# A change to a kernel

A Trainium2 kernel in raw Bass. Each change is traced through the code before it is run; then its result is given, and at the end why.

## The inputs

From the reference program:

~~~python
D_MODEL = 2048
BATCH = 1
SEQ = 256
DEPTH = 2
CHUNK = 64
N_MIXERS = 3
EPS = 1e-6
DA_HEAD_DIM = 128
DA_HEADS = D_MODEL // (2 * DA_HEAD_DIM)
DA_VALUE_DIM = 2 * DA_HEAD_DIM
Q_BLOCK = 128
S5_GROUP = 16
S5_GROUPS = D_MODEL // S5_GROUP
S5_STATE = 64
S5_DT_MIN = 0.001
S5_DT_MAX = 0.1
RET_QK_DIM = 256
RET_HEADS = D_MODEL // RET_QK_DIM
RET_V_DIM = 2 * RET_QK_DIM
ROPE_BASE = 10000.0
D_FF = 4 * D_MODEL
N_A = (DEPTH + N_MIXERS - 1) // N_MIXERS
N_B = (DEPTH + N_MIXERS - 2) // N_MIXERS
N_C = DEPTH // N_MIXERS
F32 = jnp.float32
DEPTH_2 = 1
FOX_HEAD_DIM = 128
FOX_WIDTH = D_MODEL // 2
FOX_HEADS = FOX_WIDTH // FOX_HEAD_DIM
RWKV_HEAD_DIM = 64
RWKV_WIDTH = D_MODEL // 2
RWKV_HEADS = RWKV_WIDTH // RWKV_HEAD_DIM
DECAY_LORA = max(32, int(round(D_MODEL ** 0.5 * 1.8 / 32)) * 32)
AAA_LORA = max(32, int(round(D_MODEL ** 0.5 * 1.8 / 32)) * 32)
RMS_EPS = 1e-6
GN_EPS = 64e-5
L2_EPS = 1e-12
FOX_COLS = sum(FOX_SIZES)
RWKV_COLS = sum(RWKV_SIZES)
def setup_inputs(seed=0):
    out = dict(first_inputs(seed))
    for name, value in second_inputs(seed + 1).items():
        if name != "x":
            out[name + "_2"] = value
    return out
def setup_inputs(seed=0):
    import zlib
    import numpy as np
    out = dict(_drawn_inputs(seed))
    spreads = {}
    factors = {'a_subln': 3.411,
     'b_a_re': 64.0,
     'b_a_im': 30.12,
     'b_log_dt': 36.576,
     'b_b_re': 41.192,
     'b_b_im': 44.288,
     'b_c_re': 42.984,
     'b_c_im': 45.912,
     'fox_forget_bias_2': 21.92,
     'rwkv_w2_2': 4.965,
     'rwkv_a0_2': 5.784,
     'rwkv_r_k_2': 3.746,
     'rwkv_ln_w_2': 4.389,
     'rwkv_ln_b_2': 8.0}
    for name, (base, spread) in spreads.items():
        noise = np.random.default_rng([zlib.crc32(name.encode()), seed]).standard_normal(out[name].shape)
        drawn = base * np.exp(spread * noise) if base else spread * noise
        out[name] = __import__('jax').numpy.asarray(drawn.astype(out[name].dtype))
    for name, factor in factors.items():
        out[name] = (out[name] * factor).astype(out[name].dtype)
    return out
~~~

## The kernel

This version passes the check below. Parts that the changes do not touch are left out, as marked.

~~~python
import math
from contextlib import ExitStack
import concourse.bass as bass
from concourse import mybir
F32 = mybir.dt.float32
F32R = mybir.dt.float32r
ALU = mybir.AluOpType
ACT = mybir.ActivationFunctionType
AX = mybir.AxisListType.X
P = 128
S = 256
MT = S // P
D = 2048
KT = D // P
NW = 512
UK = 2
# ... lines 17 to 37 left out
R_HD = 64
R_HEADS = H1 // R_HD
R_PAIRS = R_HEADS // 2
# ... lines 41 to 45 left out
TC = 64
LEVELS = 5
# ... lines 48 to 60 left out
S5_N = S // S5_L
# ... lines 62 to 79 left out
    def mark(self, sem, ins, *name):
        self.passed += 1
        assert self.value[name] == self.passed, (name, self.passed, self.value[name])
        ins.then_inc(sem, 1)
# ... lines 84 to 126 left out
def rwkv_steps():
    pe, act, dve = [], [], [("one",)]
    for m in range(MT):
# ... lines 130 to 134 left out
        dve += [("ka", m), ("k'", m), ("b", m), ("sum", m, 0), ("sum", m, 1), ("bo0", m), ("bo1", m), ("bon", m)]
        dve += [("kkh", m), ("rh", m), ("bh", m), ("kh", m), ("bt", m), ("kt", m)]
        dve += [("zz", i) for i in range(MT)] * (m == 0)
    ends = [[("mu", m), ("nm", m), ("yc", m), ("y2", m), ("vs", m), ("bv", m), ("sr", m), ("yn", m), ("yw", m),
             ("yb", m), ("yv", m), ("ob", m)] for m in range(MT)]
    for m in range(MT):
        pe += [("A", m, j) for j in range(4)] + [("L", m), ("AV", m)]
        act += [("AV", m, e) for e in range(2)]
        dve += [("A", m, j, e) for j in range(4) for e in range(2)]
        dve += [(name, m, k) for k in range(2) for name in ("gi", "x0", "xi")] + [("xt", m, k) for k in range(2)]
        for lv in range(1, LEVELS + 2):
            for k in range(2):
# ... lines 147 to 161 stand in the diff
    return pe, act, dve
def s5_steps():
    pe, act, dve, pool = [], [("p", 0)], [], []
    for k in range(S5_B + 5):
        pe += [("u0", k), ("u", k)] * (k < S5_B) + [("g", k - 1)] * (1 <= k <= S5_B) + [("y", k - 4)] * (4 <= k < S5_B + 4)
        pe += [("h", (k - 6) // 2)] * (k >= 6 and k % 2 == 0)
        act += [("p", k + 1)] * (k + 1 < S5_B) + [("t", k), ("d", k)] * (k < S5_B) + [("n", k - 2)] * (2 <= k <= S5_B + 1)
        act += [("e", k - 4, 0), ("e", k - 4, 1)] * (4 <= k < S5_B + 4)
        if 2 <= k <= S5_B + 1:
            dve += [("z", k - 2, 0), ("z", k - 2, 1)]
        if 1 <= k <= S5_B:
            dve += [("rc", k - 1), ("rs", k - 1), ("v", k - 1, 0), ("v", k - 1, 1)]
# ... lines 174 to 189 left out
def build(nc, I, out):
    with ExitStack() as ctx:
# ... lines 192 to 217 left out
        xH = at("xt", 0, "xH", [P, KT, S], F32R)
        xL = at("xt", 16, "xL", [P, KT, S], F32R)
        hH = at("hid", 0, "hH", [P, KT, S], F32R)
        hL = at("hid", 16, "hL", [P, KT, S], F32R)
        xn = at("mix", 0, "xn", [P, MT, D])
        gain2 = at("mix", 16, "gain2", [P, D])
        qT = at("hid", 0, "qT", [P, KT, S])
        kT = at("hid", 16, "kT", [P, KT, S])
        va = at("mix", 0, "va", [P, MT, D])
        oa = at("mix", 16, "oa", [P, MT, D])
        ms = at("mix", 32, "ms", [P, 2, 2, S])
        pd = at("mix", 36, "pd", [P, 2, S])
# ... lines 230 to 245 left out
        FW = at("mix", 16, "FW", [P, S5_HP, 2, 5 * S5_C])
# ... lines 247 to 275 left out
        fq = at("mix", 0, "fq", [P, F_HEADS, S])
        fk = at("mix", 8, "fk", [P, F_HEADS, S])
# ... lines 278 to 280 left out
        fms = at("mix", 32, "fms", [P, 2, S])
        fpd = at("mix", 34, "fpd", [P, 2, S])
# ... lines 283 to 285 left out
        kr = at("hid", 8, "kr", [P, MT, H1])
        vr = at("hid", 16, "vr", [P, MT, H1])
        zb = at("hid", 24, "zb", [P, MT, H1])
        kkrT = [at("mix", 16 * m, f"kkrT{m}", [P, R_PAIRS, 2, P]) for m in range(MT)]
        bkT = [at("mix", 16 * m + 8, f"bkT{m}", [P, R_PAIRS, 2, P]) for m in range(MT)]
# ... lines 291 to 299 left out
        bt = [at("mix", 36, "bt0", [P, H1]), at("gain", 4, "bt1", [P, H1])]
        par = at("gain", 0, "par", [P, H1])
        tmp = at("gain", 4, "tmp", [P, H1])
        A4 = [at("xt", 8 + 16 * e, f"A4{e}", [P, 8, 4, TC]) for e in range(2)]
        XG = [at("stg", 4 * k, f"XG{k}", [P, 8, 2, TC]) for k in range(2)]
        QE = at("mix", 40, "QE", [P, R_HEADS, TC])
        QO = [at("hid", 4, "QO0", [P, R_HEADS, TC]), at("hid", 8, "QO1", [P, R_HEADS, TC])]
        AV = at("mix", 44, "AV", [P, R_HEADS, R_HD])
        nU = [at("mix", 32, "nU0", [P, H1]), at("hid", 0, "nU1", [P, H1])]
        nW = at("mix", 40, "nW", [P, H1])
        MM = at("mix", 44, "MM", [P, 2, R_PAIRS, R_HD])
        ST = at("gain", 0, "ST", [P, 2, R_PAIRS, R_HD])
        yy = [at("hid", 4, "yy0", [P, H1]), at("mix", 32, "yy1", [P, H1])]
# ... lines 313 to 321 left out
        gates_dram = nc.dram_tensor("gates_scratch", (2, S, D), F32, kind="Internal").ap()
        lT = at("low", 0, "lT", [LORA + 1, 2, S])
        nct = sb("nct", [F_HEADS, S])
        rsm = sb("rsm", [P, 10, R_HEADS])
        lamT = sb("lamT", [P, MT, R_PAIRS, 2])
# ... lines 327 to 329 left out
        eye64 = sb("eye64", [P, TC])
# ... lines 331 to 336 left out
        level = sb("level", [P, LEVELS + 2, P])
# ... lines 338 to 345 left out
        RPE, RACT, RDVE = Steps(rpe_names), Steps(ract_names), Steps(rdve_names)
# ... lines 347 to 377 left out
        acc = [[ctx.enter_context(nc.psum_tensor(f"acc{a}{m}", [P, NW], F32)) for m in range(MT)] for a in range(2)]
        tp = [ctx.enter_context(nc.psum_tensor(f"tp{b}", [P, 2, S], F32)) for b in range(2)]
        wk = [ctx.enter_context(nc.psum_tensor(f"wk{b}", [P, 2, S], F32)) for b in range(2)]
# ... lines 381 to 447 left out
        r_pe, r_act, r_dve = sem("r_pe"), sem("r_act"), sem("r_dve")
# ... lines 449 to 459 left out
        def _(sp):
# ... lines 461 to 471 left out
            def stream_mlp(w1, w2):
# ... lines 473 to 475 left out
                with sp.Fori(0, FB) as b:
# ... lines 477 to 479 left out
                    for c in range(4):
                        for j in range(UNITS):
                            rows = w2[bass.ds(b * D + j * UK * P, UK * P), c * NW:(c + 1) * NW]
# ... lines 483 to 549 left out
            for j in range(UNITS):
                rows = w[j * UK * P:(j + 1) * UK * P]
                sp.wait_ge(split_done, c0 * UNITS + j + 1)
                sp.dma_start(raw[:, j % RAW, :, 0:F_HEADS],
                             rows[:, 4 * H1:4 * H1 + F_HEADS].rearrange("(k p) n -> p k n", p=P)).then_inc(raw_in[j % RAW], 16)
                sp.dma_start(raw[:, j % RAW, :, F_HEADS:LC],
                             rows[:, 8 * H1 + F_HEADS:8 * H1 + LC].rearrange("(k p) n -> p k n", p=P)).then_inc(raw_in[j % RAW], 16)
# ... lines 557 to 572 left out
            sp.dma_start(out[0, P:S, 0:H1], xn[:, 1, 0:H1]).then_inc(out_done, 16)
# ... lines 574 to 576 left out
        def _(pool):
# ... lines 578 to 638 left out
            def s5_tables():
# ... lines 640 to 683 left out
                def squared():
                    nonlocal e0, flip
                    new = epow[:, flip]
# ... lines 687 to 699 left out
                for a in range(2):
                    for lvl in range(3):
                        w = 1 << lvl
                        sh = [P, 2, S5_PAIRS, w]
                        old, new = powr[:, a, :, :, 0:w], powr[:, a, :, :, w:2 * w]
# ... lines 705 to 737 left out
                four = lambda t: t.rearrange("p a (h l) -> p a h l", h=8)
                ta, tb = four(tmul[:, 0]), four(tmul[:, 1])
                for i in range(S5_PAIRS // 8):
# ... lines 741 to 752 left out
                    rows = slice(64 * g + 16 * e, 64 * g + 16 * e + 16)
                    src = k_dram.rearrange("h q (a g c) n -> g c (h q a) n", a=4, g=2)[g][:, :, 0:(S5_L - e) * S5_C]
                    pool.dma_start(Tt[rows, :, e * S5_C:], src).then_inc(toep_in, 16)
# ... lines 756 to 759 left out
                for q in range(QT):
                    h, cols = q // 2, slice((q % 2) * NW, (q % 2 + 1) * NW)
                    for m in range(MT):
                        pool.wait_ge(xn_done, MT * (QT * 2 + q) + m + 1)
                        rows = slice(64 * h + 32 * m, 64 * h + 32 * m + 32)
                        for e in range(S5_L):
                            pool.dma_start(U2[rows, e, cols], xn[e:P:S5_L, m, q * NW:(q + 1) * NW]).then_inc(u_in[q], 16)
# ... lines 767 to 790 left out
            def delta_parameters():
# ... lines 792 to 809 left out
                pool.wait_ge(r_pe, RPE["L", 0])
# ... lines 811 to 831 left out
        def _(pe):
            t = Tally()
            def product(c, fill, par, aH, aL, mid=None, first=None, n=NW, between=None, slots=SLOTS):
                pe.wait_ge(acc_free, fill * 2 + 2)
                for j in range(UNITS):
# ... lines 837 to 843 left out
                    for u in range(UK):
                        k = j * UK + u
                        for m in range(MT):
                            rows, bank = slice(m * P, m * P + P), acc[par][m][:, 0:n]
# ... lines 848 to 850 left out
                    for u in range(UK):
                        k = j * UK + u
                        for m in range(MT):
                            rows, bank = slice(m * P, m * P + P), acc[par][m][:, 0:n]
# ... lines 855 to 1123 left out
            def first_unit(j):
# ... lines 1125 to 1128 left out
                for u in range(UK):
                    k = GLU_FIRST[j] * UK + u
                    for m in range(MT):
                        rows = slice(m * P, m * P + P)
                        nc.tensor.matmul(banks[m], hH[:, k, rows], wH[:, j % SPLIT, u], start=k == 0, stop=False)
                        nc.tensor.matmul(banks[m], hL[:, k, rows], wH[:, j % SPLIT, u], start=False, stop=False)
                pe.wait_ge(split_done, c * UNITS + (j + 1 + RAW))
                for u in range(UK):
                    k = GLU_FIRST[j] * UK + u
                    for m in range(MT):
                        rows = slice(m * P, m * P + P)
                        last = nc.tensor.matmul(banks[m], hH[:, k, rows], wL[:, j % SPLIT, u], start=False, stop=k == KT - 1)
# ... lines 1141 to 1184 left out
            def running_sums():
# ... lines 1186 to 1188 left out
                nc.tensor.matmul(cbank[:, P:S], lf[:, 2, 0], ones[:], start=True, stop=False)
                FPE.mark(f_pe, nc.tensor.matmul(cbank[:, P:S], lf[:, 2, 1], tri[:], start=False, stop=True), "cum")
# ... lines 1191 to 1243 left out
            C = [tp[0], tp[1], wk[0], wk[1]]
            C = [b[:].rearrange("p a s -> p (a s)") for b in C]
            B = [acc[0][0], acc[0][1], acc[1][0], acc[1][1]]
            B = [b[:] for b in B] + C
            def wait(name_act=None, name_dve=None):
                if name_act:
                    pe.wait_ge(r_act, RACT[name_act])
                if name_dve:
                    pe.wait_ge(r_dve, RDVE[name_dve])
            def prep_lin(m):
                pe.wait_ge(r_low_in[m], 64)
                wait(name_dve=("one",))
                if m:
                    wait(("T", m - 1, 7))
# ... lines 1258 to 1263 left out
                RPE.mark(r_pe, last, "lin", m)
            def prep_cum(m):
                wait(name_dve=("sgL", m))
                wait(("siga", m))
# ... lines 1268 to 1273 left out
                RPE.mark(r_pe, last, "cum", m)
            def prep_tot(m):
                wait(("E3", m))
                for p in range(R_PAIRS):
                    last = nc.tensor.matmul(C[3][:, 2 * p:2 * p + 2], sg[m][:, p * P:p * P + P], tot[:], start=True, stop=True)
                RPE.mark(r_pe, last, "tot", m)
            def prep_turn(m, part):
                wait(("T", m, 3) if part else ("E3", m))
                pairs = ((kkh[m][:], "kkh"), (rr[:, m], "rh")) if part else ((E1[m][:], "bh"), (E2[m][:], "kh"))
                for i, (src, name) in enumerate(pairs):
                    wait(name_dve=(name, m))
                    for q in range(2):
                        if not part and i and q:
                            wait(("lam", m))
# ... lines 1288 to 1290 left out
                        RPE.mark(r_pe, last, "T", m, 4 * part + 2 * i + q)
# ... lines 1292 to 1309 left out
                for g in parts:
                    turn(t.group + g, [(src[:, m, (2 * g + k) * P:(2 * g + k + 1) * P], tp[g % 2][:, k, m * P:m * P + P])
                                       for k in range(2) for m in range(MT)])
            pe.wait_ge(r_act, RACT["T", 1, 7])
            pe.wait_ge(f_dve, FDVE["og", 1])
            turn_half(fo, range(2))
            pe.wait_ge(acc_free, 2 * t.fill + 4)
            half = [slice(0, TC), slice(TC, P)]
            quads = [(a, b) for a in range(2) for b in range(2)]
            heads = sorted(range(R_HEADS), key=lambda h: (h % 8, h))
            nat = lambda h: 2 * (h % 8) + h // 8
            head = lambda h: slice(nat(h) * R_HD, (nat(h) + 1) * R_HD)
            place = lambda p, c, lv: half[1 - c] if p % 2 and lv in (2, 4) else half[c]
# ... lines 1323 to 1330 stand in the diff
                    elif j == 3:
                        pe.wait_ge(group_free, t.group + 6)
                    b0 = (0, 2, 6, 4)[j]
                    for pp in range(2):
                        for v in range(2):
                            for e, c in quads:
                                p = 2 * j + pp
                                o = B[b0 + e][half[c], (2 * pp + v) * P:(2 * pp + v + 1) * P]
                                last = nc.tensor.matmul(o, bkT[m][half[e], p, v, half[c]], kkrT[m][half[e], p, :, half[c]],
                                                        start=True, stop=True)
                    RPE.mark(r_pe, last, "A", m, j)
                wait(name_dve=("A", m, 1, 1))
                for p in range(R_PAIRS):
                    for e, c in quads:
                        last = nc.tensor.matmul(B[2 * e][half[c], p * TC:(p + 1) * TC], kkrT[m][half[e], p, 0, half[c]],
                                                bkT[m][half[e], p, 0, half[c]], start=True, stop=True)
                RPE.mark(r_pe, last, "L", m)
                wait(name_dve=("A", m, 3, 1))
                for h in range(R_HEADS):
                    for c in range(2):
                        last = nc.tensor.matmul(B[6 + h // 8][half[c], (h % 8) * TC:(h % 8 + 1) * TC], A4[h // 8][half[c], h % 8, 2],
                                                vr[half[c], m, head(h)], start=True, stop=True)
                RPE.mark(r_pe, last, "AV", m)
                for lv in range(LEVELS + 1):
                    q = QO[m] if lv % 2 else QE
                    for k in range(2):
                        if lv:
                            wait(("H", m, lv, k, 1), ("Q", m, lv, k, 1))
                        else:
                            wait(("AV", m, 1) if k else None, ("xi", m, k))
                        if lv < LEVELS:
                            for p in range(8):
                                cols = slice((p // 2) * TC, (p // 2 + 1) * TC)
                                for c in range(2):
                                    r = place(p, c, lv)
                                    g = XG[k][r, p, 1] if lv else A4[k][r, p, 0]
                                    last = nc.tensor.matmul(B[2 * k + p % 2][place(p, c, lv + 1), cols], g, q[r, 8 * k + p],
                                                            start=True, stop=True)
                            RPE.mark(r_pe, last, "G", m, lv + 1, k)
                        for p in range(8):
                            for c in range(2):
                                r = place(p, c, lv)
                                if 0 < lv < LEVELS - 1:
                                    x, cols = XG[k][r, p], slice((p // 2) * P, (p // 2 + 1) * P)
                                else:
                                    x, cols = XG[k][r, p, 0] if lv else A4[k][r, p, 0], slice((p // 2) * TC, (p // 2 + 1) * TC)
                                last = nc.tensor.matmul(B[4 + 2 * k + p % 2][place(p, c, lv + 1), cols], q[r, 8 * k + p], x,
                                                        start=True, stop=True)
                        RPE.mark(r_pe, last, "H", m, lv + 1, k)
                wait(("H", m, LEVELS + 1, 1, 1))
                for name, b0 in (("U", 0), ("W", 2)):
                    for h in heads:
                        for c in range(2):
                            src = kkh[m][half[c], head(h)] if name == "U" else AV[half[c], h]
                            last = nc.tensor.matmul(B[b0 + nat(h) // 8][half[c], (nat(h) % 8) * TC:(nat(h) % 8 + 1) * TC],
                                                    XG[h // 8][half[c], h % 8, 0], src, start=True, stop=True)
# ... lines 1387 to 1426 stand in the diff
                        wait(name_dve=("S", m, 0))
                    for p in range(R_PAIRS):
                        for e in range(2):
# ... lines 1430 to 1436 stand in the diff
                                                    start=True, stop=True)
                    RPE.mark(r_pe, last, "O", m, c)
            t.group += 4
            pe.wait_ge(r_dve, RDVE["S", 1, 1])
            pe.wait_ge(group_free, t.group + 2)
            c0, f0, g0 = t.chunk, t.fill, t.group + 4
            def mixed_turn(c):
                pe.wait_ge(mix_done, 2 * c + 2)
                turn_stg(g0 + 2 * c, c % 2)
            for c in range(4):
                for j in range(UNITS):
                    par = j // HALF
# ... lines 1449 to 1460 left out
                    for u in range(UK):
                        k = j * UK + u
                        for m in range(MT):
                            rows, bank = slice(m * P, m * P + P), acc[par][m][:]
                            nc.tensor.matmul(bank, xH[:, k, rows], wH[:, j % SPLIT, u], start=k % 8 == 0, stop=False)
                            nc.tensor.matmul(bank, xL[:, k, rows], wH[:, j % SPLIT, u], start=False, stop=False)
                    pe.wait_ge(split_done, (c0 + c) * UNITS + (j + 1 + RAW))
                    for u in range(UK):
                        k = j * UK + u
                        for m in range(MT):
                            rows, bank = slice(m * P, m * P + P), acc[par][m][:]
                            last = nc.tensor.matmul(bank, xH[:, k, rows], wL[:, j % SPLIT, u], start=False, stop=k % 8 == 7)
# ... lines 1473 to 1483 left out
            def last_high(j, m):
                for u in range(UK):
                    k, rows = j * UK + u, slice(m * P, m * P + P)
                    nc.tensor.matmul(acc[1][m][:], hH[:, k, rows], wH[:, j % SPLIT, u], start=k == 0, stop=False)
                    nc.tensor.matmul(acc[1][m][:], hL[:, k, rows], wH[:, j % SPLIT, u], start=False, stop=False)
            def last_low(j, m):
                for u in range(UK):
                    k, rows = j * UK + u, slice(m * P, m * P + P)
                    last = nc.tensor.matmul(acc[1][m][:], hH[:, k, rows], wL[:, j % SPLIT, u], start=False, stop=k == KT - 1)
# ... lines 1493 to 1511 left out
        def _(act):
            t = Tally()
            def split(c, half, small=False, units=None):
                for j in units or range(half * HALF, half * HALF + HALF):
# ... lines 1516 to 1519 left out
                    nc.scalar.copy(wH[:, j % SPLIT, :, 0:n], raw[:, j % RAW, :, 0:n]).then_inc(high_done, 1)
# ... lines 1521 to 1564 left out
            def high(n, nh, bank, dst):
                act.wait_ge(group_done, n + 1)
                nc.scalar.copy(dst, tp[bank][:]).then_inc(group_high, 1)
# ... lines 1568 to 1672 left out
            def qk_turned(w, kind):
                for g in range(2):
# ... lines 1675 to 1677 left out
                    nc.scalar.copy(dst[:, k:k + 2], tp[g][:]).then_inc(group_free, 1)
# ... lines 1679 to 1697 left out
            def turned_probs(i):
# ... lines 1699 to 1702 left out
                nc.scalar.copy(pT[:, i % 2].rearrange("p k q -> p (k q)")[:, 0:nk], tp[i % 2][:, 0, 0:nk]).then_inc(group_free, 1)
# ... lines 1704 to 1710 left out
            def head_norm(j):
                four = slice(4 * j, 4 * j + 4)
# ... lines 1713 to 1782 left out
            nc.scalar.copy(rs4, tp[0][:, 0, 0:S5_L]).then_inc(rs_in, 1)
# ... lines 1784 to 1797 left out
            def turned_inputs(b):
# ... lines 1799 to 1801 left out
                SACT.mark(s_act, nc.scalar.copy(ut[:, b % 4].rearrange("p x n -> p (x n)"), acc[1][0][:, 0:4 * S5_N]), "t", b)
# ... lines 1803 to 1826 left out
            for k in range(S5_B + 5):
# ... lines 1828 to 1836 left out
                if k >= 6 and k % 2 == 0:
                    j = (k - 6) // 2
                    act.wait_ge(group_done, n0 + j + 1)
                    nc.scalar.copy(hH[:, j:j + 9:8].rearrange("p k (n s) -> p k s n", s=S5_L),
# ... lines 1841 to 1887 left out
            def small_out():
                act.wait_ge(f_pe, FPE["lT",])
                FACT.mark(f_act, nc.scalar.copy(lT[0:LORA], tp[0][0:LORA]), "lT")
                FACT.mark(f_act, nc.scalar.activation(nct[:], tp[1][0:F_HEADS, 0], ACT.Copy, scale=-1.0 / F_SCALE), "nc")
            def second_turned(c):
                if c < 4:
                    for g in range(2):
# ... lines 1895 to 1897 left out
                        nc.scalar.copy(dst[:, k:k + 2], tp[g][:]).then_inc(group_free, 1)
# ... lines 1899 to 1940 left out
            def fox_turned(i):
                nk = (i % 2 + 1) * P
                act.wait_ge(f_pe, FPE["ft", i])
                FACT.mark(f_act, nc.scalar.copy(fpT[:, i % 2].rearrange("p k q -> p (k q)")[:, 0:nk], tp[i % 2][:, 0, 0:nk]), "ft", i)
            def fox_out(i):
                h, qt = i // 2, i % 2
                act.wait_ge(f_pe, FPE["fv", i])
                FACT.mark(f_act, nc.scalar.copy(fo[:, qt, h * F_HD:(h + 1) * F_HD], tp[i % 2][:, 1, 0:F_HD]), "fv", i)
# ... lines 1949 to 1963 left out
            C = [tp[0], tp[1], wk[0], wk[1]]
            C = [b[:].rearrange("p a s -> p (a s)") for b in C]
            B = [acc[0][0], acc[0][1], acc[1][0], acc[1][1]]
            B = [b[:] for b in B] + C
            halves = [slice(0, NW), slice(NW, H1)]
            def factor(name, dst, bank, m):
                nc.scalar.activation(dst[:, halves[0]], C[bank], ACT.Exp, scale=NEG_DECAY)
                RACT.mark(r_act, nc.scalar.activation(dst[:, halves[1]], C[bank + 1], ACT.Exp, scale=NEG_DECAY), name, m)
            def prep_slot(p):
                if p == 2:
                    RACT.mark(r_act, nc.scalar.copy(decayR[:], decay[:]), "decay")
                if p == 5:
                    act.wait_ge(shift_out, 17)
                    for i in range(MT):
                        RACT.mark(r_act, nc.scalar.activation(zs[:, i], zb[:, i], ACT.Sigmoid), "sz", i)
# ... lines 1979 to 1981 left out
                if s == 1:
                    act.wait_ge(r_dve, RDVE["kks", m])
                    RACT.mark(r_act, nc.scalar.activation(rsm[:, 1], rsm[:, 0], ACT.Sqrt), "sqrt", m)
                    act.wait_ge(r_pe, RPE["lin", m])
# ... lines 1986 to 1988 left out
                    RACT.mark(r_act, nc.scalar.activation(sg[m][:, halves[1]], C[1], ACT.Sigmoid), "sigw", m)
                    act.wait_ge(r_act, RACT["sigw", m])
                    RACT.mark(r_act, nc.scalar.copy(sgH[m][:], sg[m][:]), "sgH", m)
                    nc.scalar.activation(sa[m][:, halves[0]], C[2], ACT.Sigmoid)
                    RACT.mark(r_act, nc.scalar.activation(sa[m][:, halves[1]], C[3], ACT.Sigmoid), "siga", m)
                if s == 3:
                    act.wait_ge(r_dve, RDVE["sum", m, 1])
                    RACT.mark(r_act, nc.scalar.activation(E2[m][:], E1[m][:], ACT.Exp, scale=-NEG_DECAY), "E2", m)
                    RACT.mark(r_act, nc.scalar.activation(E1[m][:], E1[m][:], ACT.Exp, scale=NEG_DECAY), "E1", m)
                    act.wait_ge(r_dve, RDVE["bon", m])
                    factor("E0", bt[m], 0, m)
                    factor("E3", par, 2, m)
                if s == 6:
                    act.wait_ge(r_pe, RPE["tot", m])
                    RACT.mark(r_act, nc.scalar.activation(lamT[:, m].rearrange("p a c -> p (a c)"), C[3][:, 0:2 * R_PAIRS], ACT.Exp), "lam", m)
                if s in (7, 9):
                    if s == 7:
                        act.wait_ge(r_dve, RDVE["bt", m])
                    for i in range(2 * s - 14, 2 * s - 10):
                        dst = (bkT if i < 4 else kkrT)[m][:, 4 * (i % 2):4 * (i % 2) + 4, (i // 2) % 2]
                        act.wait_ge(r_pe, RPE["T", m, i])
                        RACT.mark(r_act, nc.scalar.copy(dst, C[i % 4].rearrange("p (a t) -> p a t", a=4)), "T", m, i)
# ... lines 2011 to 2017 left out
            def end(m):
                act.wait_ge(r_dve, RDVE["vs", m])
                RACT.mark(r_act, nc.scalar.activation(rsm[:, 5], rsm[:, 4], ACT.Sqrt, bias=gn_eps, scale=1.0 / R_HD), "sd", m)
            for m in range(MT):
                act.wait_ge(r_pe, RPE["AV", m])
                for e in range(2):
                    RACT.mark(r_act, nc.scalar.copy(AV[:, 8 * e:8 * e + 8].rearrange("p a s -> p (a s)"), B[6 + e]), "AV", m, e)
                for lv in range(1, LEVELS + 2):
                    for k in range(2):
                        act.wait_ge(r_pe, RPE["H", m, lv, k])
                        for i in range(2):
                            x, b = XG[k].rearrange("p (a i) v t -> p a i v t", i=2)[:, :, i], B[4 + 2 * k + i]
                            if 1 < lv < LEVELS:
                                h = nc.scalar.copy(x.rearrange("p a v t -> p a (v t)"), b.rearrange("p (a w) -> p a w", a=4))
                            else:
                                h = nc.scalar.copy(x[:, :, 1 if lv == 1 else 0], b[:, 0:4 * TC].rearrange("p (a t) -> p a t", a=4))
                            RACT.mark(r_act, h, "H", m, lv, k, i)
                for name, dst, b0 in (("U", nU[m], 0), ("W", nW, 2)):
                    act.wait_ge(r_pe, RPE[name, m])
                    for q in range(2):
# ... lines 2038 to 2049 stand in the diff
                if c == 1:
                    act.wait_ge(r_dve, RDVE["yb", 1])
                if c >= 2:
                    act.wait_ge(mix_done, 2 * (c - 1))
                for g in range(2):
                    act.dma_start(gg[:, c % 2, g], gates[g][:, :, c * NW:(c + 1) * NW]).then_inc(gates_in[c % 2], 16)
            load_gates(0)
            split(t.chunk, 1, units=(4,))
            end(MT - 1)
            split(t.chunk, 1, units=(5, 6))
            high_half(8)
            split(t.chunk, 1, units=(7,))
            g0 = t.group
# ... lines 2063 to 2093 left out
            act.dma_start(out[0, P:S, H1:D], xn[:, 1, H1:D]).then_inc(out_done2, 16)
        @block.vector
        def _(dve):
            t = Tally()
            def split(c, half, small=False, units=None):
                for j in units or range(half * HALF, half * HALF + HALF):
# ... lines 2100 to 2274 left out
            lv = lamv[:].rearrange("p (a b) d -> p a b d", b=2)
            nc.vector.tensor_tensor(lamp[:], lv[:, :, 0], lv[:, :, 1], ALU.mult).then_inc(lam_step, 1)
# ... lines 2277 to 2292 left out
            def own(*name):
                dve.wait_ge(d_dve, DDVE[name])
            def masks(i):
# ... lines 2296 to 2298 left out
                if i >= 2:
                    own("prob", i - 2)
# ... lines 2301 to 2322 left out
            def head_norm(j):
                four = slice(4 * j, 4 * j + 4)
# ... lines 2325 to 2389 left out
            def factors():
                dve.wait_ge(s5_act, 4)
                sn, cs, mag = sv[:, 6], sv[:, 10], sv[:, 5]
# ... lines 2393 to 2427 left out
            def phases():
                dve.wait_ge(s5_turn, 1)
                for g in range(2):
                    half = slice(64 * g, 64 * g + 64)
                    src = wk[0][half].rearrange("p a s -> p (a s)")[:, 0:3 * P].rearrange("p (v s g) -> p v s g", v=3, g=2)
                    nc.vector.tensor_copy(srs[half], src[:, :, :, g]).then_inc(s5_back, 1)
            def turned_matrices(b, dst, sign):
                for g in range(2):
                    half = slice(64 * g, 64 * g + 64)
# ... lines 2437 to 2455 left out
            def powers(h, j):
# ... lines 2457 to 2464 left out
                old, new = [[FW[:, :, r, S5_C * i:S5_C * i + S5_C] for r in range(2)] for i in (j, j + 1)]
# ... lines 2466 to 2642 left out
            def shift_mix(n):
                c = 9 + n
                dst = (rr, kr, vr, zb)[n // 2]
# ... lines 2646 to 2701 left out
            C = [tp[0], tp[1], wk[0], wk[1]]
            C = [b[:].rearrange("p a s -> p (a s)") for b in C]
            B = [acc[0][0], acc[0][1], acc[1][0], acc[1][1]]
            B = [b[:] for b in B] + C
            hd = lambda t: t.rearrange("p (h n) -> p h n", n=R_HD)
            wide = lambda t: t.unsqueeze(2).broadcast_to([P, R_HEADS, R_HD])
            over = lambda t: t.unsqueeze(1).broadcast_to([P, 8, TC])
            eight = lambda b: b.rearrange("p (a t) -> p a t", a=8)
            TT = nc.vector.tensor_tensor
            def step(ins, *name):
                RDVE.mark(r_dve, ins, *name)
            def own(*name):
                dve.wait_ge(r_dve, RDVE[name])
            def normed_keys(m):
                if m:
                    dve.wait_ge(r_pe, RPE["T", m - 1, 7])
                kk = kkh[m]
                dve.wait_ge(r_par_in, 16 * (3 * m + 1))
                step(TT(kk[:], kr[:, m], par[:], ALU.mult), "kk0", m)
                own("kk0", m)
                step(TT(tmp[:], kk[:], kk[:], ALU.mult), "kk2", m)
                own("kk2", m)
                step(nc.vector.tensor_reduce(rsm[:, 0], hd(tmp[:]), AX, ALU.add), "kks", m)
            def keys_scaled(m):
                kk = kkh[m]
                dve.wait_ge(r_act, RACT["sqrt", m])
                step(nc.vector.tensor_scalar(rsm[:, 1], rsm[:, 1], L2_EPS, None, ALU.max), "kkm", m)
                own("kkm", m)
                step(nc.vector.reciprocal(rsm[:, 2], rsm[:, 1]), "kkr", m)
                own("kkr", m)
                step(TT(hd(kk[:]), hd(kk[:]), wide(rsm[:, 2]), ALU.mult), "kk", m)
                dve.wait_ge(r_act, RACT["sgH", m])
                step(TT(sgL[m][:], sg[m][:], sgH[m][:].bitcast(F32), ALU.subtract), "sgL", m)
            def keys_mixed(m):
                dve.wait_ge(r_act, RACT["siga", m])
                dve.wait_ge(r_par_in, 16 * (3 * m + 2))
                step(nc.vector.scalar_tensor_tensor(tmp[:], sa[m][:], -1.0, par[:], ALU.add, ALU.mult), "ka", m)
                own("ka", m)
                step(nc.vector.scalar_tensor_tensor(kr[:, m], tmp[:], 1.0, kr[:, m], ALU.add, ALU.mult), "k'", m)
                own("kk", m)
                step(TT(sa[m][:], kkh[m][:], sa[m][:], ALU.mult), "b", m)
            def running(m):
                dve.wait_ge(r_pe, RPE["cum", m])
                for q in range(2):
                    cols = slice(q * NW, (q + 1) * NW)
                    step(TT(E1[m][:, cols], C[q], sg[m][:, cols], ALU.add), "sum", m, q)
            def bonus(m):
                own("k'", m)
                step(TT(tmp[:], rr[:, m], kr[:, m], ALU.mult), "bo0", m)
                own("bo0", m)
                dve.wait_ge(r_par_in, 16 * (3 * m + 3))
                step(TT(tmp[:], tmp[:], par[:], ALU.mult), "bo1", m)
                own("bo1", m)
                step(nc.vector.tensor_reduce(rsm[:, 8 + m], hd(tmp[:]), AX, ALU.add), "bon", m)
            def decayed(m):
                dve.wait_ge(r_act, RACT["E3", m])
                step(TT(kkh[m][:], kkh[m][:], bt[m][:], ALU.mult), "kkh", m)
                step(TT(rr[:, m], rr[:, m], E1[m][:], ALU.mult), "rh", m)
                own("rh", m)
                step(TT(E1[m][:], sa[m][:], E2[m][:], ALU.mult), "bh", m)
            def prep_slot(p):
# ... lines 2763 to 2765 left out
                if p == 10:
                    for i in range(MT):
                        dve.wait_ge(r_act, RACT["sz", i])
                        step(TT(zb[:, i], zb[:, i], zs[:, i], ALU.mult), "zz", i)
# ... lines 2770 to 2783 left out
                if s == 5:
                    own("bh", m)
                    step(TT(E2[m][:], kr[:, m], E2[m][:], ALU.mult), "kh", m)
                if s == 6:
                    own("kkh", m)
                    step(TT(bt[m][:], sa[m][:], par[:], ALU.mult), "bt", m)
                    step(TT(kr[:, m], kr[:, m], par[:], ALU.mult), "kt", m)
# ... lines 2791 to 2794 left out
            own("kt", 1)
            nc.vector.memset(ST[:, 0], 0.0).then_inc(shift_mul, 1)
            def end_mean(m):
                y = yy[m]
                own("O", m, 1)
                step(nc.vector.tensor_reduce(rsm[:, 3], hd(y[:]), AX, ALU.add), "mu", m)
                own("mu", m)
                step(nc.vector.tensor_scalar(rsm[:, 3], rsm[:, 3], -1.0 / R_HD, None, ALU.mult), "nm", m)
            def end_centre(m):
                y = yy[m]
                own("nm", m)
                step(TT(hd(y[:]), hd(y[:]), wide(rsm[:, 3]), ALU.add), "yc", m)
            def end_square(m):
                y = yy[m]
                own("yc", m)
                step(TT(y2[:], y[:], y[:], ALU.mult), "y2", m)
            def end_sums(m):
                own("y2", m)
                step(nc.vector.tensor_reduce(rsm[:, 4], hd(y2[:]), AX, ALU.add), "vs", m)
            def end_gated(m):
                y = yy[m]
                own("vs", m)
                step(TT(hd(y2[:]), hd(vr[:, m]), wide(rsm[:, 8 + m]), ALU.mult), "bv", m)
                dve.wait_ge(r_act, RACT["sd", m])
                step(nc.vector.reciprocal(rsm[:, 7], rsm[:, 5]), "sr", m)
                own("sr", m)
                step(TT(hd(y[:]), hd(y[:]), wide(rsm[:, 7]), ALU.mult), "yn", m)
                dve.wait_ge(r_ln_in, 32)
                own("yn", m)
                step(TT(y[:], y[:], lnw[:], ALU.mult), "yw", m)
                own("yw", m)
                step(TT(y[:], y[:], lnb[:], ALU.add), "yb", m)
                own("yb", m)
                step(TT(y[:], y[:], y2[:], ALU.add), "yv", m)
                own("yv", m)
                step(TT(zb[:, m], zb[:, m], y[:], ALU.mult), "ob", m)
            low_half(0, range(2))
            for m in range(MT):
                for j in range(4):
# ... lines 2834 to 2837 left out
                    dve.wait_ge(r_pe, RPE["A", m, j])
                    b0 = (0, 2, 6, 4)[j]
                    for e in range(2):
                        dst = A4[e][:, 2 * j:2 * j + 2].rearrange("p a (v w) t -> p (a v) w t", v=2)
                        step(TT(dst, B[b0 + e].rearrange("p (a w t) -> p a w t", a=4, w=2),
                                mask2[:, :, 0:TC].unsqueeze(1).broadcast_to([P, 4, 2, TC]), ALU.mult), "A", m, j, e)
                dve.wait_ge(r_pe, RPE["L", m])
# ... lines 2845 to 2847 left out
                for k in range(2):
                    h8 = slice(8 * k, 8 * k + 8)
                    own("A", m, 3, k)
                    step(TT(A4[k][:, :, 0], A4[k][:, :, 0], over(eye64[:]), ALU.add), "gi", m, k)
                    step(TT(QE[:, h8], eight(B[2 * k]), over(level[:, 0, 0:TC]), ALU.mult), "x0", m, k)
                    own("x0", m, k)
                    step(TT(QE[:, h8], QE[:, h8], over(eye64[:]), ALU.add), "xi", m, k)
                for k in range(2):
                    own("gi", m, k)
                    step(TT(XG[k][:, :, 0], A4[k][:, :, 0], over(level[:, 1, 0:TC]), ALU.mult), "xt", m, k)
                for lv in range(1, LEVELS + 1):
                    for k in range(2):
                        q = (QO[m] if lv % 2 else QE)[:, 8 * k:8 * k + 8].rearrange("p (a i) t -> p a i t", i=2)
                        by = level[:, lv + 1, 0:TC].unsqueeze(1).broadcast_to([P, 4, TC])
                        dve.wait_ge(r_pe, RPE["G", m, lv, k])
# ... lines 2863 to 2878 stand in the diff
                        own("S", m, 0)
                    if c or m:
                        dve.wait_ge(r_pe, RPE["O", m, 0] if c else RPE["O", m - 1, 1])
# ... lines 2882 to 2895 stand in the diff
            end_mean(1)
            end_centre(1)
            end_square(1)
            end_sums(1)
            end_gated(1)
            low_half(8, range(2))
            split(t.chunk, 1, units=(4,))
            low_half(8, range(2, 4))
            t.high += 4
            t.group += 4
            c0, f0, h0 = t.chunk, t.fill, t.high
            def mixed_low(c):
                for g in range(2):
                    k = 4 * c + 2 * g
                    low(h0 + 2 * c + g, g, hH[:, k:k + 2], hL[:, k:k + 2])
            def gated(c, g):
                dve.wait_ge(unit_used, (c0 + c) * UNITS + ((g + 1) * HALF + SPLIT))
                dve.wait_ge(gates_in[c % 2], 32 * (c // 2 + 1))
                for m in range(MT):
                    v = gg[:, c % 2, g, m]
                    TT(v, v, acc[g][m][:], ALU.mult).then_inc(acc_free, 1)
            def mixed(c):
# ... lines 2918 to 2921 left out
                for m in range(MT):
                    TT(stg[:, c % 2, m], gg[:, c % 2, 0, m], gg[:, c % 2, 1, m], ALU.add).then_inc(mix_done, 1)
# ... lines 2924 to 2964 left out
def kernel(**inputs):
# ... lines 2966 to 2975 left out
    out = nc.dram_tensor("out_0_dram", (1, S, D), F32, kind="ExternalOutput").ap()
# ... lines 2977 to 2979 left out
~~~

## The check

Each version is built for the chip and then run in the instruction-level simulator with its race detector on. The run must end, and the outputs must be finite and agree with the reference within bounds. A version can fail by a data race, a semaphore race, a deadlock, NaN or inf, wrong values, a read of memory that it has not written, or a refusal by the build. The simulator fills memory that was never written with NaN and refuses most reads of bytes that still belong to an earlier tile.

## Change 1, to the kernel above

~~~diff
--- before.py
+++ after.py
@@ -147,15 +147,16 @@
                 pe += [("G", m, lv, k)] if lv <= LEVELS else []
                 pe += [("H", m, lv, k)]
                 dve += [("Q", m, lv, k, i) for i in range(2)] if lv <= LEVELS else []
+                dve += [("put", m, lv)] if k and lv < LEVELS else []
                 act += [("H", m, lv, k, i) for i in range(2)]
         if m:
             dve += ends[0]
-        pe += [("U", m), ("W", m), ("M", m), ("R", m), ("N", m), ("Y", m), ("S", m, 0), ("O", m, 0), ("S", m, 1), ("O", m, 1)]
+        pe += [("U", m), ("W", m), ("MR", m), ("NY", m), ("S", m, 0), ("O", m, 0), ("S", m, 1), ("O", m, 1)]
         act += [(name, m, q) for name in "UW" for q in range(2)] + [("sd", 0)] * m
-        act += [(name, m, q) for name in "MY" for q in range(2)]
-        dve += [("R", m, c) for c in range(2)]
+        act += [(name, m, q) for name in "MY" for q in range(4)]
+        dve += [("R", m, q) for q in range(4)]
         for c in range(2):
-            dve += [("sl", m, c), ("sn", m, c), ("S", m, c)]
+            dve += [("sl", m, c), ("sn", m, c, 0), ("sn", m, c, 1), ("S", m, c)]
         dve += [("O", m, e) for e in range(2)]
     act += [("sd", 1)]
     dve += ends[1]
@@ -1323,8 +1324,8 @@
             for m in range(MT):
                 for j in range(4):
                     if m:
-                        if j == 2:
-                            wait(("Y", m - 1, 1))
+                        if j in (1, 2):
+                            wait(("Y", m - 1, 2 * j - 1))
                         wait(name_dve=("O", m - 1, 1) if j == 3 else ("S", m - 1, 1))
                     elif j == 2:
                         turn_half(fo, range(2, 4))
@@ -1387,40 +1388,34 @@
                     RPE.mark(r_pe, last, name, m)
                 wait(("U", m, 1))
                 for p in range(R_PAIRS):
-                    for c, e in quads:
+                    for e, c in quads:
                         cols = slice(p * P + 64 * e, p * P + 64 * e + 64)
-                        last = nc.tensor.matmul(B[c][half[e], p * TC:(p + 1) * TC], nU[m][half[c], cols], bt[m][half[c], cols],
-                                                start=True, stop=True)
-                RPE.mark(r_pe, last, "M", m)
-                for p in range(R_PAIRS):
-                    for c, e in quads:
-                        cols = slice(p * P + 64 * e, p * P + 64 * e + 64)
-                        last = nc.tensor.matmul(B[4 + c][half[e], p * TC:(p + 1) * TC], nU[m][half[c], cols], A4[e][half[c], p, 1],
-                                                start=True, stop=True)
-                RPE.mark(r_pe, last, "R", m)
+                        o = B[4 * c + p // 4][half[e], (p % 4) * P:(p % 4 + 1) * P]
+                        u = nU[m][half[c], cols]
+                        if e:
+                            nc.tensor.matmul(o[:, 0:TC], u, bt[m][half[c], cols], start=True, stop=True)
+                            last = nc.tensor.matmul(o[:, TC:P], u, A4[e][half[c], p, 1], start=True, stop=True)
+                        else:
+                            last = nc.tensor.matmul(o, u, A4[e][half[c], p, 0:2], start=True, stop=True)
+                RPE.mark(r_pe, last, "MR", m)
                 wait(("W", m, 1))
                 for p in range(R_PAIRS):
-                    for c, e in quads:
+                    for e in range(2):
                         cols = slice(p * P + 64 * e, p * P + 64 * e + 64)
-                        nc.tensor.matmul(B[2 + c][half[e], p * TC:(p + 1) * TC], kr[half[c], m, cols], vr[half[c], m, cols],
-                                         start=True, stop=False)
-                    for c, e in quads:
-                        cols = slice(p * P + 64 * e, p * P + 64 * e + 64)
-                        last = nc.tensor.matmul(B[2 + c][half[e], p * TC:(p + 1) * TC], bt[m][half[c], cols], nW[half[c], cols],
-                                                start=False, stop=True)
-                RPE.mark(r_pe, last, "N", m)
-                for h in heads:
-                    cols = slice((nat(h) % 8) * TC, (nat(h) % 8 + 1) * TC)
-                    for c in range(2):
-                        nc.tensor.matmul(B[6 + nat(h) // 8][half[c], cols], A4[h // 8][half[c], h % 8, 1], nW[half[c], head(h)],
-                                         start=True, stop=False)
-                    for c in range(2):
-                        last = nc.tensor.matmul(B[6 + nat(h) // 8][half[c], cols], A4[h // 8][half[c], h % 8, 3], vr[half[c], m, head(h)],
-                                                start=False, stop=True)
-                RPE.mark(r_pe, last, "Y", m)
+                        for c in range(2):
+                            o = B[(2, 6)[c] + e][:, p * TC:(p + 1) * TC]
+                            four = A4[e][half[c]].rearrange("q a v t -> q (a v t)")[:, 4 * p * TC:]
+                            v = vr[half[c], m, cols]
+                            if e and p == R_PAIRS - 1:
+                                nc.tensor.matmul(o[0:TC], A4[e][half[c], p, 3], v, start=True, stop=False)
+                                nc.tensor.matmul(o[TC:P], kr[half[c], m, cols], v, start=True, stop=False)
+                            else:
+                                nc.tensor.matmul(o, four[:, (2 + e) * TC:(4 + e) * TC], v, start=True, stop=False)
+                            last = nc.tensor.matmul(o, four[:, e * TC:(2 + e) * TC], nW[half[c], cols], start=False, stop=True)
+                RPE.mark(r_pe, last, "NY", m)
                 for c in range(2):
                     if c == 0:
-                        wait(("M", m, 1))
+                        wait(("M", m, 1), ("R", m, 1))
                         if m:
                             wait(name_dve=("S", m - 1, 1))
                     else:
@@ -1430,7 +1425,7 @@
                             last = nc.tensor.matmul(B[c][half[e], p * TC:(p + 1) * TC], MM[half[e], c, p], ST[half[e], c, p],
                                                     start=True, stop=True)
                     RPE.mark(r_pe, last, "S", m, c)
-                    wait(name_dve=("R", m, 1))
+                    wait(("M", m, 3), ("R", m, 3))
                     for p in range(R_PAIRS):
                         for e in range(2):
                             last = nc.tensor.matmul(B[4 + e][half[c], p * TC:(p + 1) * TC], kkrT[m][half[e], p, 1, half[c]], ST[half[e], c, p],
@@ -2038,12 +2033,17 @@
                         RACT.mark(r_act, nc.scalar.mul(dst[:, q * NW:(q + 1) * NW], B[b0 + q], -1.0), name, m, q)
                 if m:
                     end(m - 1)
-                act.wait_ge(r_pe, RPE["M", m])
+                act.wait_ge(r_pe, RPE["MR", m])
                 for c in range(2):
-                    RACT.mark(r_act, nc.scalar.copy(MM[:, c].rearrange("p a s -> p (a s)"), B[c]), "M", m, c)
-                act.wait_ge(r_pe, RPE["Y", m])
-                for q in range(2):
-                    RACT.mark(r_act, nc.scalar.copy(yy[m][:, q * NW:(q + 1) * NW], B[6 + q]), "Y", m, q)
+                    for q in range(2):
+                        both = B[4 * c + q].rearrange("p (a v s) -> p a v s", a=4, v=2)
+                        RACT.mark(r_act, nc.scalar.copy(MM[:, c, 4 * q:4 * q + 4], both[:, :, 0]), "M", m, 2 * c + q)
+                act.wait_ge(r_pe, RPE["NY", m])
+                for c in range(2):
+                    for e in range(2):
+                        y = yy[m][c * TC:(c + 1) * TC].rearrange("p (a e s) -> p a e s", e=2, s=R_HD)[:, :, e]
+                        b = B[(2, 6)[c] + e][(1 - e) * TC:(2 - e) * TC].rearrange("p (a s) -> p a s", a=8)
+                        RACT.mark(r_act, nc.scalar.copy(y, b), "Y", m, 2 * c + e)
             for b in range(2):
                 act.wait_ge(gate_out[b], 64)
             def load_gates(c):
@@ -2863,16 +2863,23 @@
                         for i in range(2):
                             g = B[2 * k + i][:, 0:4 * TC].rearrange("p (a t) -> p a t", a=4)
                             step(TT(q[:, :, i], g, by, ALU.mult), "Q", m, lv, k, i)
+                        if k and lv < LEVELS:
+                            by_head = (kr[:, m] if lv in (1, 4) else bt[m][:]).rearrange("p (a e s) -> p a e s", e=2, s=R_HD)
+                            dst, of = ((A4[0][:, :, 2], by_head[:, :, 0]), (A4[1][:, :, 2], by_head[:, :, 1]),
+                                       (A4[0][:, :, 0], by_head[:, :, 0]), (A4[1][:, 1:8, 0], by_head[:, 0:7, 1]))[lv - 1]
+                            step(nc.vector.tensor_copy(dst, of), "put", m, lv)
                 if m:
                     end_mean(0)
                     end_centre(0)
                     end_square(0)
                     end_sums(0)
                     end_gated(0)
-                dve.wait_ge(r_pe, RPE["R", m])
+                dve.wait_ge(r_pe, RPE["MR", m])
                 for c in range(2):
-                    dst = kkrT[m][:, :, 1, c * TC:(c + 1) * TC]
-                    step(TT(dst, dst, eight(B[4 + c]), ALU.add), "R", m, c)
+                    for q in range(2):
+                        dst = kkrT[m][:, 4 * q:4 * q + 4, 1, c * TC:(c + 1) * TC]
+                        both = B[4 * c + q].rearrange("p (a v s) -> p a v s", a=4, v=2)
+                        step(TT(dst, dst, both[:, :, 1], ALU.add), "R", m, 2 * c + q)
                 for c in range(2):
                     new = ST[:, 1 - c]
                     if c:
@@ -2882,14 +2889,16 @@
                     else:
                         dve.wait_ge(shift_mul, 17)
                     step(TT(new, ST[:, c], lamT[:, m, :, c:c + 1].broadcast_to([P, R_PAIRS, R_HD]), ALU.mult), "sl", m, c)
-                    dve.wait_ge(r_pe, RPE["N", m])
+                    dve.wait_ge(r_pe, RPE["NY", m])
                     own("sl", m, c)
-                    step(TT(new, new, eight(B[2 + c]), ALU.add), "sn", m, c)
+                    for e in range(2):
+                        rows = slice(e * TC, (e + 1) * TC)
+                        step(TT(new[rows], new[rows], eight(B[(2, 6)[c] + e])[rows], ALU.add), "sn", m, c, e)
                     dve.wait_ge(r_pe, RPE["S", m, c])
-                    own("sn", m, c)
+                    own("sn", m, c, 1)
                     step(TT(new, new, eight(B[c]), ALU.add), "S", m, c)
                 dve.wait_ge(r_pe, RPE["O", m, 1])
-                dve.wait_ge(r_act, RACT["Y", m, 1])
+                dve.wait_ge(r_act, RACT["Y", m, 3])
                 for e in range(2):
                     dst = yy[m][:].rearrange("p (a e s) -> p a e s", e=2, s=R_HD)[:, :, e]
                     step(TT(dst, dst, eight(B[4 + e]), ALU.add), "O", m, e)
~~~

### Trace

1. The diff, hunk by hunk.
 - `rwkv_steps`: adds `("put", m, lv)`; merges M and R into `MR`, N and Y into `NY`; M, Y and R get four marks each, and `sn` gets two per c.
 - PE, `A` of m=1: the Y wait now stands at j=1 and j=2.
 - PE products: `MR` into B[0], B[1], B[4], B[5]; `NY` into B[2], B[3], B[6], B[7]; changed waits before S and O.
 - ACT: four M copies into `MM`, four Y copies into `yy[m]`.
 - DVE: `put` copies of `kr` and `bt` into A4 slots 0 and 2; R by bank; `sn` by row half; the O wait on `("Y", m, 3)`.

2. Step tables. `mark` asserts program order.
 - DVE: at lv=1..4 with k=1, `put` follows Q(lv,1,1) in both table and code. lv=5 has none on either side. R is marked 0..3 as `2 * c + q`, then sl, sn 0, sn 1, S per c.
 - ACT: M 0..3, then Y 0..3.
 - PE: U, W, MR, NY, S0, O0, S1, O1.
 All agree. The printed lines keep no wait on a deleted name; the left-out lines cannot be examined.

3. What do the A4 slots hold? In `A`, v picks b or k and w picks kk or r, so slot 0 = b·kk, 1 = b·r, 2 = k·kk, 3 = k·r.
 - lv=1: kr's even heads go to A4[0] slot 2.
 - lv=2: bt's odd heads go to A4[1] slot 2.
 - lv=3: bt's even heads go to A4[0] slot 0.
 - lv=4: kr's odd heads 0..6 go to A4[1] slot 0 of places 1..7.
 A4[0] is then bt, bR, kt, kR. A4[1] at p has bR, bt, kR in slots 1, 2, 3, and kt of p is in slot 0 of p+1. Shapes are [128, 8, 64], or [128, 7, 64] at lv=4, on both sides.

4. Does a `put` overwrite a live slot? Slot 2 is last read by the AV matmuls. At lv=1 DVE has passed `dve.wait_ge(r_pe, RPE["G", m, lv, k])` with k=1, and G(1,1) follows AV on PE. Slot 0 is read as `A4[k][r, p, 0]` by G and H of PE's lv=0, and by DVE's `xt`. PE issues H(m,1,1) before G(m,3,1), the wait ahead of the lv=3 put; the Trainium skill's tensor-engine page states that MATMULs complete in program order. `xt` precedes PE's level-1 reads, which wait for Q marks behind it on r_dve. The overwrites are ordered.

5. Are the sources of `put` finished and live? `own("kt", 1)` stands ahead of the loop and covers `bt` and `kt` of both m. kr covers hid 8..16 KiB: kr[:, 0] is 8..12 and kr[:, 1] is 12..16. QO[1] is at hid 8, so it overwrites only kr[:, 0], in m=1 behind G(1,1,0), which follows NY of m=0. bt0 at mix 36..40 touches neither nU0 (32..36) nor QE (40..44); bt1 at gain 4..8 is clear of ST at 0..4.

6. Does PE see the puts? At lv=5 it waits for `("Q", m, 5, k, 1)`. Q(m,5,..) is marked after put(m,4), so that r_dve count includes all four puts. MR and NY come later.

7. MR values. For p=0, c=0, e=0: `o` is B[0][0:64, 0:128], the left operand nU is 64 by 64, and the right `A4[0][half[0], 0, 0:2]` is bt then bR: columns 0:64 are M and 64:128 are R. For e=1 two matmuls use bt and slot 1. At p=7, c=1 the bank is B[5], columns 384:512, within 512. ACT places `both[:, :, 0]` in MM[:, c, 4q:4q+4], DVE adds `both[:, :, 1]` into kkrT at the same p. Row tile c=0 writes banks 0 and 1, c=1 banks 4 and 5, so two row tiles never meet in one bank. U's copies were waited for by `("U", m, 1)`, and B[4], B[5] were freed by `("H", m, LEVELS + 1, 1, 1)`.

8. NY values. e=0: columns 2·64:4·64 are kt, kR against v, then bt, bR against nW; rows 0:64 are state, 64:128 output. e=1: 3·64:5·64 are kR_p and kt_p; then bR, bt; rows 0:64 are output, 64:128 state. At p=6 the slice ends in slot 0 of place 7. At p=7, where it would leave the tile, the split branch reads slot 3 and `kr`. Place 0's slot 0 in A4[1] is never used in `NY`.

9. Accumulation in NY. Each start/stop pair is issued back to back. The next p's start clears bits bank-wide but not data, and earlier pairs are closed. At the p=7 split, two starts cover quadrants 0-1 and 2-3 separately, and the full-height accumulating matmul finds all bits set. c=0 goes to B[2+e], c=1 to B[6+e], again one row tile per bank. `("W", m, 1)` frees B[2], B[3].

10. Readers of NY. ACT takes rows `(1 - e) * TC`, the output half, into yy rows of c, head columns 2p+e. DVE takes rows `e * TC`, the state half, matching ST[half[e]]. Both may read one bank together, in different quadrants, which the Trainium skill's PSUM page reports as clean. yy0 shares QO0's bytes and yy1 nU0's; their PE readers precede NY.

11. Readers of MR. After MR, ACT copies B[0], B[1], B[4], B[5] over all partitions while DVE reads the same banks in the same order, with no order between them. Is that a conflict? Columns are disjoint and both are reads, so no byte depends on order. The Trainium skill's PSUM page does say that ScalarE and VectorE reads of one bank × quadrant collide on silicon. In the old code ACT read banks 0, 1 and DVE 4, 5. Whether the check's detector counts two reads is not settled by the printed lines; this stays open as the main risk.

12. Reuse of banks. S writes B[0], B[1] after M 1 and R 1, O writes B[4], B[5] after M 3 and R 3. For m=1, A j=0 and j=1 wait for S(0,1), covering sn; j=1 adds Y(0,1) for B[2], B[3]; j=2 waits Y(0,3) for B[6], B[7]; j=3 waits O(0,1). MM overwrites AV only after MR, behind W.

13. After the loop, could the gate product write acc[1] = B[2], B[3] while ACT still copies Y of m=1? `RDVE["S", 1, 1]` does not cover Y. acc[1] starts at j=4, whose wH is made by ACT's `split(t.chunk, 1, units=(4,))`, issued after Y. PE's wait on that unit is in left-out lines, but its shown `split_done` covers low halves too late for the first matmul; a high-half wait is what the operand needs. No fault is printed.

14. Weighing. Values, marks and write hazards hold. The riskiest new data access is the five-slot view of A4[1] in NY, closed by `A4[1][:, 1:8, 0]` and the Q(m,5) wait. The remaining doubt is the parallel read of step 11, a bank conflict only if read pairs are counted. The forecast is a pass.

Verdict before the run: it passes the check (chance of passing: 74 in 100).

### Result

The version failed with a data race.

~~~text
PsumBankConflict: PSUM bank conflict (core 0): Activation READ(acc00) and the earlier DVE READ(acc00) both use PSUM bank 0, partitions 0-31, and nothing orders them: the earlier instruction is DVE instruction #1837 and engine Activation is only synchronized with DVE instructions through #1836.
Prior Instruction I-28387 : DVE TensorTensor wait:S[r_pe]>=53 out=[dt.float32@kkrT0_121_set+128:[[2048, 128], [256, 4], [1, 64]]] in=[dt.float32@kkrT0_121_set+128:[[2048, 128], [256, 4], [1, 64]], dt.float32@acc00_set+64:[[512, 128], [128, 4], [1, 64]]] op=AluOpType.add  update:S[r_dve]++1
Current Instruction I-24366 : ACT TensorCopy wait:S[r_pe]>=53 out=[dt.float32@MM_157_set:[[1024, 128], [1, 256]]] in=[dt.float32@acc00_set:[[512, 128], [128, 4], [1, 64]]]  update:S[r_act]++1
~~~

## Trying a fix

Step 11 found it: DVE instruction #1837, I-28387, is the m=0 `R` add on kkrT0, and ACT's I-24366 is the `M` copy. Both wait only for r_pe>=53 and read acc00, bank 0. Each `R` read needs its bank's `M` mark.

~~~diff
--- before.py
+++ after.py
@@ -2878,4 +2878,5 @@
                 for c in range(2):
                     for q in range(2):
+                        dve.wait_ge(r_act, RACT["M", m, 2 * c + q])
                         dst = kkrT[m][:, 4 * q:4 * q + 4, 1, c * TC:(c + 1) * TC]
                         both = B[4 * c + q].rearrange("p (a v s) -> p a v s", a=4, v=2)
~~~

The wait puts each DVE read behind ACT's copy of the same bank, in all four banks and both m. No cycle arises: ACT's `M` copies need `MR` and, through `end(0)`, only DVE marks ahead of `R`. No mark or count changes. The `NY` readers use different quadrants. What remains is a second fault behind this one, such as the acc[1] reuse of step 13 or the views in `NY`; a pass is likelier. Chance of passing: 80 in 100.

The patched version passed the check.

The run confirms that the DVE reads needed an order behind ACT's copies; the patched version was not run on a chip. The patch cures the fault. It gives up the overlap of the two reads of one bank: reads of different banks may still overlap, and the packed products stay. The kept wait on `RPE["MR", m]` is now redundant, since each M mark follows it. No other printed pair needs mending.

## Why change 1 failed

The deciding rule, stated by the message and by the PSUM page that step 11 cites, is that two engines may not touch one bank and quadrant unordered, two reads included. Before the change the layout protected these lines: M lay in `B[c]` and R in `B[4 + c]`, so no bank had both readers.

On a chip the results could be wrong: that page reports `PSUM_COLLISION` and mostly wrong data when ScalarE and VectorE reads of one bank and quadrant overlap in time. This version was not run on a chip.

The trace in hindsight. Step 11 found the exact pair and stated that nothing orders the two engines, then left it open: "Whether the check's detector counts two reads is not settled". Step 14 turned that into a pass. It assumed that the check might accept unordered reads of disjoint columns, although the page it cited counts reads against reads and the check lists a race detector. The two bare waits on `RPE["MR", m]` were enough to decide.

Step 11's "no byte depends on order" is also wrong for the chip, since colliding reads mostly return wrong data. Step 10's pair is separate: Y and `sn` also share banks, but for each e they take opposite 64-row halves, so different quadrants. The patched version leaves that pair alone and passed the check.

To carry over. When a change packs two products into one PSUM bank and ScalarE and VectorE each read one of them in the same 32-partition quadrant, look for a wait between the two readers: a shared wait on the matmul does not order them, and disjoint columns do not separate them.
